# A change to a kernel

A Trainium2 kernel in Tile. Each change is traced through the code before it is run; then its result is given, and at the end why.

## The inputs

From the reference program:

~~~python
D_MODEL = 1024
BATCH = 1
SEQ = 2048
DEPTH = 1
CHUNK = 64
N_MIXERS = 3
PLE_DIM = 256
D_FF = 4 * D_MODEL
NORM_EPS = 1e-6
SSM_GROUP = 16
SSM_GROUPS = D_MODEL // SSM_GROUP
SSM_STATE = 64
DT_MIN = 1e-3
DT_MAX = 1e-1
CONV_WIDTH = 3
FOX_HEAD_DIM = 64
FOX_HEADS = D_MODEL // FOX_HEAD_DIM
Q_BLOCK = 128
N_SSM_LAYERS = len(range(0, DEPTH, N_MIXERS))
N_CONV_LAYERS = len(range(1, DEPTH, N_MIXERS))
N_FOX_LAYERS = len(range(2, DEPTH, N_MIXERS))
kernel_name = "interleaved_s5_shortconv_fox_trunk"
_drawn_inputs = setup_inputs
def setup_inputs(seed: int = 0) -> dict:
    key = jax.random.key(seed)
    ks = jax.random.split(key, 26)
    f32 = jnp.float32
    nrm = lambda k, shape, s: jax.random.normal(k, shape, f32) * s
    gain = lambda k, shape: 1.0 + 0.05 * jax.random.normal(k, shape, f32)
    ns, nc, nf = N_SSM_LAYERS, N_CONV_LAYERS, N_FOX_LAYERS
    G, P, H = SSM_GROUPS, SSM_STATE, SSM_GROUP
    lam_im_init = jnp.broadcast_to(jnp.arange(P, dtype=f32) * math.pi, (ns, G, P))
    return {
        "x": nrm(ks[0], (BATCH, SEQ, D_MODEL), 1.0),
        "p": nrm(ks[1], (DEPTH, BATCH, SEQ, PLE_DIM), 1.0),
        "norm_mix": gain(ks[2], (DEPTH, D_MODEL)),
        "norm_ffn": gain(ks[3], (DEPTH, D_MODEL)),
        "norm_ple": gain(ks[4], (DEPTH, D_MODEL)),
        "norm_final": gain(ks[5], (D_MODEL,)),
        "ssm_lam_re": -0.5 + 0.01 * jax.random.normal(ks[6], (ns, G, P), f32),
        "ssm_lam_im": lam_im_init + 0.01 * jax.random.normal(ks[7], (ns, G, P), f32),
        "ssm_log_dt": jax.random.uniform(ks[8], (ns, G), f32, math.log(DT_MIN), math.log(DT_MAX)),
        "ssm_b_re": nrm(ks[9], (ns, G, P, H), (2 * H) ** -0.5),
        "ssm_b_im": nrm(ks[10], (ns, G, P, H), (2 * H) ** -0.5),
        "ssm_c_re": nrm(ks[11], (ns, G, H, P), (2 * P) ** -0.5),
        "ssm_c_im": nrm(ks[12], (ns, G, H, P), (2 * P) ** -0.5),
        "ssm_d": nrm(ks[13], (ns, D_MODEL), 1.0),
        "ssm_w_glu": nrm(ks[14], (ns, D_MODEL, 2 * D_MODEL), D_MODEL ** -0.5),
        "conv_w_in": nrm(ks[15], (nc, D_MODEL, 3 * D_MODEL), D_MODEL ** -0.5),
        "conv_w": nrm(ks[16], (nc, CONV_WIDTH, D_MODEL), CONV_WIDTH ** -0.5),
        "conv_w_out": nrm(ks[17], (nc, D_MODEL, D_MODEL), D_MODEL ** -0.5),
        "fox_w_in": nrm(ks[18], (nf, D_MODEL, 3 * D_MODEL + FOX_HEADS), D_MODEL ** -0.5),
        "fox_b_f": 3.0 + 0.5 * jax.random.normal(ks[19], (nf, FOX_HEADS), f32),
        "fox_w_out": nrm(ks[20], (nf, D_MODEL, D_MODEL), D_MODEL ** -0.5),
        "mlp_w1": nrm(ks[21], (DEPTH, D_MODEL, D_FF), D_MODEL ** -0.5),
        "mlp_w2": nrm(ks[22], (DEPTH, D_FF, D_MODEL), D_FF ** -0.5),
        "ple_w": nrm(ks[23], (DEPTH, PLE_DIM, D_MODEL), PLE_DIM ** -0.5),
        "ple_gate_w": nrm(ks[24], (DEPTH, D_MODEL, D_MODEL), D_MODEL ** -0.5),
    }
def setup_inputs(seed=0):
    import zlib
    import numpy as np
    out = dict(_drawn_inputs(seed))
    spreads = {}
    factors = {'norm_mix': 2.73,
     'norm_ple': 26.102,
     'ssm_lam_re': 64.0,
     'ssm_log_dt': 2.669,
     'ssm_b_re': 10.042,
     'ssm_b_im': 9.838,
     'ssm_c_re': 3.74,
     'ssm_c_im': 10.011}
    for name, (base, spread) in spreads.items():
        noise = np.random.default_rng([zlib.crc32(name.encode()), seed]).standard_normal(out[name].shape)
        drawn = base * np.exp(spread * noise) if base else spread * noise
        out[name] = __import__('jax').numpy.asarray(drawn.astype(out[name].dtype))
    for name, factor in factors.items():
        out[name] = (out[name] * factor).astype(out[name].dtype)
    return out
~~~

## The kernel

This version passes the check below.

~~~python
import math
from contextlib import ExitStack
import concourse.bass as bass
import concourse.tile as tile
from concourse import mybir
from concourse.masks import make_identity
from concourse._compat import with_exitstack
F32 = mybir.dt.float32
F32R = mybir.dt.float32r
I32 = mybir.dt.int32
AF = mybir.ActivationFunctionType
ALU = mybir.AluOpType
PSUM = bass.MemoryType.PSUM
DRAM = bass.MemoryType.DRAM
P = 128
L = 2048
D = 1024
G = 64
H = 16
S = 64
T = 8
C = 128
HALF = T * C
KT = D // P
DFF = 4 * D
PLE = 256
EPS = 1e-6
NOCT = 8
MAGIC = 12582912.0
MANUAL = {mybir.EngineType.PE, mybir.EngineType.DVE, mybir.EngineType.Activation}
@with_exitstack
def trunk(
    ctx: ExitStack,
    tc: tile.TileContext,
    x: bass.AP,
    p: bass.AP,
    norm_mix: bass.AP,
    norm_ffn: bass.AP,
    norm_ple: bass.AP,
    norm_final: bass.AP,
    lam_re: bass.AP,
    lam_im: bass.AP,
    log_dt: bass.AP,
    b_re: bass.AP,
    b_im: bass.AP,
    c_re: bass.AP,
    c_im: bass.AP,
    d_skip: bass.AP,
    w_glu: bass.AP,
    w1: bass.AP,
    w2: bass.AP,
    ple_w: bass.AP,
    gate_w: bass.AP,
    out: bass.AP,
    dbg=None,
):
    nc = tc.nc
    pe, dve, act, pool, sp = nc.tensor, nc.vector, nc.scalar, nc.gpsimd, nc.sync
    def dump(name, ap):
        if dbg and name in dbg:
            sp.dma_start(out=dbg[name], in_=ap)
    xv = x[0].rearrange("(b c t) d -> b c t d", b=2, t=T)
    ov = out[0].rearrange("(b c t) d -> b c t d", b=2, t=T)
    pv = p[0, 0].rearrange("(b c t) d -> b c t d", b=2, t=T)
    def tt(o, a, b, op):
        return dve.tensor_tensor(out=o, in0=a, in1=b, op=op)
    def mul(o, a, b):
        return tt(o, a, b, ALU.mult)
    def add(o, a, b):
        return tt(o, a, b, ALU.add)
    def sub(o, a, b):
        return tt(o, a, b, ALU.subtract)
    def ts(o, a, s1, op0, s2=None, op1=None):
        if s2 is None:
            return dve.tensor_scalar(out=o, in0=a, scalar1=s1, scalar2=None, op0=op0)
        return dve.tensor_scalar(out=o, in0=a, scalar1=s1, scalar2=s2, op0=op0, op1=op1)
    def stt(o, a, s, b, op0, op1):
        return dve.scalar_tensor_tensor(out=o, in0=a, scalar=s, in1=b, op0=op0, op1=op1)
    def f32(ap):
        return ap.bitcast(F32)
    const = ctx.enter_context(tc.tile_pool(name="const", bufs=1))
    small = ctx.enter_context(tc.tile_pool(name="small", bufs=2))
    actp = ctx.enter_context(tc.tile_pool(name="actp", bufs=32))
    ps_tp = ctx.enter_context(tc.tile_pool(name="ps_tp", bufs=2, space=PSUM))
    ps_s5 = ctx.enter_context(tc.tile_pool(name="ps_s5", bufs=2, space=PSUM))
    ps_mm = ctx.enter_context(tc.tile_pool(name="ps_mm", bufs=4, space=PSUM))
    dram = ctx.enter_context(tc.tile_pool(name="dram", bufs=1, space=DRAM))
    w_d = dram.tile([NOCT, P, 8 * P], F32, name="w_d")
    v_d = dram.tile([NOCT, P, 8 * P], F32, name="v_d")
    k_d = dram.tile([G, H, 15 * H], F32, name="k_d")
    y_d = dram.tile([KT, 2, P, 512], F32, name="y_d")
    pp_d = dram.tile([2, T, P, D], F32, name="pp_d")
    ident = const.tile([P, P], F32, name="ident")
    make_identity(nc, ident)
    al = const.tile([P, 8, NOCT, 2, 2, 4], F32, name="al")
    carry = const.tile([P, 2, 32], F32, name="carry")
    dve.memset(carry, 0.0)
    g_ffn = const.tile([P, KT], F32, name="g_ffn")
    g_ple = const.tile([P, KT], F32, name="g_ple")
    def rstd_of(ss, n, name):
        v = small.tile([P, T], F32, tag="rs_v", name=f"v_{name}")[:, :n]
        ts(v, ss, 1.0 / D, ALU.mult, EPS, ALU.add)
        h = small.tile([P, T], I32, tag="rs_h", name=f"h_{name}")[:, :n]
        ts(h, v.bitcast(I32), 1, ALU.logical_shift_right)
        hf = small.tile([P, T], F32, tag="rs_f", name=f"hf_{name}")[:, :n]
        dve.tensor_copy(out=hf, in_=h)
        yi = small.tile([P, T], I32, tag="rs_i", name=f"yi_{name}")[:, :n]
        ts(yi, hf, -1.0, ALU.mult, 1597463007.0, ALU.add)
        y = yi.bitcast(F32)
        for k in range(3):
            q = small.tile([P, T], F32, tag="rs_q", name=f"q{k}_{name}")[:, :n]
            mul(q, y, y)
            stt(q, q, -0.5, v, ALU.mult, ALU.mult)
            y2 = small.tile([P, T], F32, tag=f"rs_y{k}", name=f"y{k}_{name}", bufs=4 if k == 2 else 2)[:, :n]
            stt(y2, q, 1.5, y, ALU.add, ALU.mult)
            y = y2
        return y
    def stat_loads(hb):
        tiles = []
        for t in range(T):
            for k in range(2):
                tl = actp.tile([P, 512], F32, tag="act", name=f"xld_{hb}_{t}_{k}")
                sp.dma_start(out=tl, in_=xv[hb, :, t, k * 512:(k + 1) * 512])
                tiles.append((t, k, tl))
        return tiles
    def stat_squares(hb, tiles):
        ss = small.tile([P, 2, T], F32, tag="ss", name=f"ss_{hb}")
        for t, k, tl in tiles:
            act.activation(tl, tl, AF.Square, accum_out=ss[:, k, t:t + 1])
        return ss
    def stat_rstd(hb, ss):
        s1 = small.tile([P, T], F32, tag="s1", name=f"s1_{hb}")
        add(s1, ss[:, 0], ss[:, 1])
        return rstd_of(s1[:, :], T, f"x{hb}")
    s5 = ExitStack()
    par = s5.enter_context(tc.tile_pool(name="par", bufs=1, side="right"))
    tmp = ExitStack()
    pr0 = tmp.enter_context(tc.tile_pool(name="pr0", bufs=1, side="right"))
    lamn = pr0.tile([G, 2, 2, S], F32, name="lamn")
    for d in range(2):
        sp.dma_start(out=lamn[:, 0, d], in_=lam_re[0])
        sp.dma_start(out=lamn[:, 1, d], in_=lam_im[0])
    ldt = pr0.tile([P, G], F32, name="ldt")
    sp.dma_start(out=ldt, in_=log_dt[0].partition_broadcast(P))
    bn = [pr0.tile([G, 2 * S, H], F32, name=f"bn{i}") for i in range(2)]
    cn = [pr0.tile([G, H, 2 * S], F32, name=f"cn{i}") for i in range(2)]
    for i, b in enumerate((b_re, b_im)):
        sp.dma_start(out=bn[i][:, 0:S], in_=b[0])
        pool.tensor_copy(out=bn[i][:, S:], in_=bn[i][:, 0:S])
    xs0 = stat_loads(0)
    for i, c in enumerate((c_re, c_im)):
        sp.dma_start(out=cn[i][:, :, 0:S], in_=c[0])
        pool.tensor_copy(out=cn[i][:, :, S:], in_=cn[i][:, :, 0:S])
    gmix = pr0.tile([P, D], F32, name="gmix")
    sp.dma_start(out=gmix, in_=norm_mix[0].partition_broadcast(P))
    dn = pr0.tile([H, 2, 4, 32], F32, name="dn")
    pool.memset(dn, 0.0)
    sp.dma_start(out=dn[:, 0, :, 0:H], in_=d_skip[0].rearrange("(j q h) -> j q h", q=4, h=H))
    sp.dma_start(out=dn[:, 1, :, 0:H], in_=norm_mix[0].rearrange("(j q h) -> j q h", q=4, h=H))
    gn = pr0.tile([KT, 2, P], F32, name="gn")
    sp.dma_start(out=gn[:, 0], in_=norm_ffn[0].rearrange("(k q) -> k q", q=P))
    sp.dma_start(out=gn[:, 1], in_=norm_ple[0].rearrange("(k q) -> k q", q=P))
    zpad = pr0.tile([P, KT, 7 * H], F32, name="zpad")
    pool.memset(zpad, 0.0)
    sp.dma_start(
        out=k_d[:].rearrange("(a b) h r -> (b h) a r", b=8)[:, :, 0:7 * H], in_=zpad)
    def ptile(name, shape=(P, G), dt=F32):
        return pr0.tile(list(shape), dt, name=name)
    tpl = ps_tp.tile([P, 2, G], F32, tag="tp", name="tp_lam")
    for i in range(2):
        pe.transpose(out=tpl[:, i], in_=lamn[:, i].rearrange("g d s -> g (d s)"),
                     identity=ident[0:G, 0:G])
    lam = ptile("lam", (P, 2, G))
    act.copy(lam, tpl)
    lr, li = lam[:, 0], lam[:, 1]
    tps = ps_tp.tile([P, 64], F32, tag="tp", name="tp_small")
    pe.transpose(out=tps[:, 0:16], in_=dn[:, 0].rearrange("j q h -> j (q h)"), identity=ident[0:H, 0:H])
    pe.transpose(out=tps[:, 16:32], in_=dn[:, 1].rearrange("j q h -> j (q h)"), identity=ident[0:H, 0:H])
    pe.transpose(out=tps[:, 32:40], in_=gn[:, 0], identity=ident[0:KT, 0:KT])
    pe.transpose(out=tps[:, 40:48], in_=gn[:, 1], identity=ident[0:KT, 0:KT])
    act.copy(g_ffn, tps[:, 32:40])
    act.copy(g_ple, tps[:, 40:48])
    dm = ptile("dm", (P, 2, H))
    act.copy(dm, tps[:, 0:32].rearrange("p (a b) -> p a b", a=2))
    dl = ptile("dl", (P, H))
    mul(dl, dm[:, 0], dm[:, 1])
    mask16 = ptile("mask16", (P, H))
    add(mask16, ident[:, 0:16], ident[:, 32:48])
    add(mask16, mask16, ident[:, 64:80])
    add(mask16, mask16, ident[:, 96:112])
    dg = par.tile([P, H, H], F32, name="dg")
    mul(dg, dl[:].unsqueeze(2).broadcast_to([P, H, H]), mask16[:].unsqueeze(1).broadcast_to([P, H, H]))
    LOG2E = 1.4426950408889634
    LN2_HI = 0.693145751953125
    LN2_LO = 1.4286067653301404e-06
    def exp_of(o, a, name):
        xc = ptile(f"xc_{name}")
        ts(xc, a, -87.0, ALU.max, 88.5, ALU.min)
        t = ptile(f"t_{name}")
        ts(t, xc, LOG2E, ALU.mult, MAGIC + 127.0, ALU.add)
        n = ptile(f"n_{name}")
        ts(n, t, MAGIC + 127.0, ALU.subtract)
        r = ptile(f"r_{name}")
        stt(r, n, -LN2_HI, xc, ALU.mult, ALU.add)
        stt(r, n, -LN2_LO, r, ALU.mult, ALU.add)
        q = ptile(f"q_{name}")
        ts(q, r, 1.0 / 5040, ALU.mult)
        for k in range(6, 0, -1):
            stt(q, q, 1.0 / math.factorial(k), r, ALU.add, ALU.mult)
        e = ptile(f"e_{name}", dt=I32)
        ts(e, t[:].bitcast(I32), 0x1FF, ALU.bitwise_and, 23, ALU.logical_shift_left)
        stt(o, q, 1.0, e[:].bitcast(F32), ALU.add, ALU.mult)
    dt = ptile("dt")
    exp_of(dt, ldt, "dt")
    th = ptile("th")
    mul(th, li, dt)
    la = ptile("la")
    mul(la, lr, dt)
    mag = ptile("mag")
    exp_of(mag, la, "mag")
    t_sc = ptile("t_sc")
    ts(t_sc, th, 2.0 / math.pi, ALU.mult, MAGIC, ALU.add)
    n_sc = ptile("n_sc")
    ts(n_sc, t_sc, MAGIC, ALU.subtract)
    r_sc = ptile("r_sc")
    stt(r_sc, n_sc, -1.5703125, th, ALU.mult, ALU.add)
    stt(r_sc, n_sc, -4.837512969970703e-4, r_sc, ALU.mult, ALU.add)
    stt(r_sc, n_sc, -7.549789948768648e-8, r_sc, ALU.mult, ALU.add)
    z_sc = ptile("z_sc")
    mul(z_sc, r_sc, r_sc)
    sn = ptile("sn")
    ts(sn, z_sc, -1.9515295891e-4, ALU.mult, 8.3321608736e-3, ALU.add)
    mul(sn, sn, z_sc)
    stt(sn, sn, -1.6666654611e-1, z_sc, ALU.add, ALU.mult)
    mul(sn, sn, r_sc)
    add(sn, sn, r_sc)
    cs = ptile("cs")
    ts(cs, z_sc, 2.443315711809948e-5, ALU.mult, -1.388731625493765e-3, ALU.add)
    mul(cs, cs, z_sc)
    stt(cs, cs, 4.166664568298827e-2, z_sc, ALU.add, ALU.mult)
    stt(cs, cs, -0.5, z_sc, ALU.add, ALU.mult)
    ts(cs, cs, 1.0, ALU.add)
    qi = ptile("qi", dt=I32)
    fo = ptile("fo")
    go = ptile("go")
    ts(qi, t_sc[:].bitcast(I32), 1, ALU.bitwise_and)
    dve.tensor_copy(out=fo, in_=qi)
    ts(go, fo, -1.0, ALU.mult, 1.0, ALU.add)
    t_c1 = ptile("t_c1")
    ts(t_c1, t_sc, 1.0, ALU.add)
    sg = []
    for i, src in enumerate((t_sc, t_c1)):
        si = ptile(f"si{i}", dt=I32)
        ts(si, src[:].bitcast(I32), 2, ALU.bitwise_and)
        sf = ptile(f"sf{i}")
        dve.tensor_copy(out=sf, in_=si)
        sm = ptile(f"sm{i}")
        ts(sm, sf, -1.0, ALU.mult, 1.0, ALU.add)
        sgm = ptile(f"sgm{i}")
        mul(sgm, sm, mag)
        sg.append(sgm)
    pw_r = par.tile([P, 9, G], F32, name="pw_r")
    pw_i = par.tile([P, 9, G], F32, name="pw_i")
    pool.memset(pw_r[:, 0], 1.0)
    pool.memset(pw_i[:, 0], 0.0)
    a_r, a_i = pw_r[:, 1], pw_i[:, 1]
    u1, u2, u3, u4 = ptile("u1"), ptile("u2"), ptile("u3"), ptile("u4")
    mul(u1, sn, go)
    mul(u2, cs, fo)
    mul(u3, cs, go)
    mul(u4, sn, fo)
    add(u1, u1, u2)
    add(u3, u3, u4)
    mul(a_i, u1, sg[0])
    mul(a_r, u3, sg[1])
    nr = ptile("nr")
    ts(nr, a_r, -1.0, ALU.add)
    dn1, dn2, rden = ptile("dn1"), ptile("dn2"), ptile("rden")
    mul(dn1, lr, lr)
    mul(dn2, li, li)
    add(dn1, dn1, dn2)
    dve.reciprocal(out=rden, in_=dn1)
    m1, m2, m3, m4 = ptile("m1"), ptile("m2"), ptile("m3"), ptile("m4")
    mul(m1, nr, lr)
    mul(m2, a_i, li)
    mul(m3, a_i, lr)
    mul(m4, nr, li)
    add(m1, m1, m2)
    sub(m3, m3, m4)
    c1, c2 = ptile("c1"), ptile("c2")
    mul(c1[0:S], m1[0:S], rden[0:S])
    mul(c1[S:P], m3[S:P], rden[S:P])
    stt(c2[0:S], m3[0:S], -1.0, rden[0:S], ALU.mult, ALU.mult)
    mul(c2[S:P], m1[S:P], rden[S:P])
    z1 = par.tile([P, G + 1, H], F32, name="z1")
    z2 = par.tile([P, G, H], F32, name="z2")
    y1 = par.tile([P, G, H], F32, name="y1")
    y2 = par.tile([P, G, H], F32, name="y2")
    zt = pr0.tile([P, G, H], F32, name="zt")
    zm = z1[:, 0:G]
    pool.memset(z1[:, G], 0.0)
    def dup_t(src_of, i, hh):
        ps = ps_mm.tile([P, 8, G], F32, tag="mm", name=f"bc_{i}_{hh}")
        for h in range(8):
            pe.transpose(out=ps[:, h], in_=src_of(hh * 8 + h), identity=ident[0:G, 0:G])
        return ps[:].rearrange("p h g -> p g h")
    for i, (cc, dst) in enumerate(((c1, zm), (c2, zt))):
        for hh in range(2):
            ps = dup_t(lambda h: bn[i][:, :, h], i, hh)
            hs = slice(hh * 8, hh * 8 + 8)
            mul(dst[:, :, hs], cc[:].unsqueeze(2).broadcast_to([P, G, 8]), ps)
    add(zm, zm, zt)
    mul(zm, zm, gmix[:].rearrange("p (g h) -> p g h", h=H))
    act.activation(z2[0:S], z1[S:P, 0:G], AF.Copy, scale=-1.0)
    act.activation(z2[S:P], z1[0:S, 0:G], AF.Copy)
    for hh in range(2):
        hs = slice(hh * 8, hh * 8 + 8)
        ps = dup_t(lambda h: cn[0][:, h, :], 2, hh)
        act.activation(y1[0:S, :, hs], ps[0:S], AF.Copy)
        act.activation(y2[S:P, :, hs], ps[S:P], AF.Copy, scale=-1.0)
        ps = dup_t(lambda h: cn[1][:, h, :], 3, hh)
        act.activation(y1[S:P, :, hs], ps[S:P], AF.Copy, scale=-1.0)
        act.activation(y2[0:S, :, hs], ps[0:S], AF.Copy, scale=-1.0)
    for lo, n in ((1, 1), (2, 2), (4, 4)):
        q1 = pr0.tile([P, 4, G], F32, tag="q1", name=f"q1_{lo}", bufs=2)[:, :n]
        q2 = pr0.tile([P, 4, G], F32, tag="q2", name=f"q2_{lo}", bufs=2)[:, :n]
        q3 = pr0.tile([P, 4, G], F32, tag="q3", name=f"q3_{lo}", bufs=2)[:, :n]
        q4 = pr0.tile([P, 4, G], F32, tag="q4", name=f"q4_{lo}", bufs=2)[:, :n]
        ar, ai = pw_r[:, 1:n + 1], pw_i[:, 1:n + 1]
        br = pw_r[:, lo:lo + 1].broadcast_to([P, n, G])
        bi = pw_i[:, lo:lo + 1].broadcast_to([P, n, G])
        mul(q1, ar, br)
        mul(q2, ai, bi)
        mul(q3, ar, bi)
        mul(q4, ai, br)
        sub(pw_r[:, lo + 1:lo + 1 + n], q1, q2)
        add(pw_i[:, lo + 1:lo + 1 + n], q3, q4)
    def pair(k, kind, r):
        return al[:, k, :, kind, r]
    sq = [small.tile([P, NOCT, 4], F32, name=f"sq{i}", bufs=1) for i in range(2)]
    for e in range(2):
        ls = slice(e * S, e * S + S)
        pr = pw_r[ls, 8].rearrange("p (o i e) -> p e o i", e=2, i=4)[:, e]
        pi = pw_i[ls, 8].rearrange("p (o i e) -> p e o i", e=2, i=4)[:, e]
        pool.tensor_copy(out=pair(0, 0, 0)[ls], in_=pr)
        pool.tensor_copy(out=pair(0, 1, 0)[ls], in_=pi)
    for k in range(8):
        r, i_ = pair(k, 0, 0), pair(k, 1, 0)
        pool.tensor_copy(out=pair(k, 0, 1), in_=r)
        pool.tensor_scalar(out=pair(k, 1, 1), in0=i_, scalar1=-1.0, scalar2=None, op0=ALU.mult)
        if k < 7:
            pool.tensor_tensor(out=sq[0], in0=r, in1=r, op=ALU.mult)
            pool.tensor_tensor(out=sq[1], in0=i_, in1=i_, op=ALU.mult)
            pool.tensor_tensor(out=pair(k + 1, 0, 0), in0=sq[0], in1=sq[1], op=ALU.subtract)
            pool.tensor_tensor(out=sq[0], in0=r, in1=i_, op=ALU.mult)
            pool.tensor_scalar(out=pair(k + 1, 1, 0), in0=sq[0], scalar1=2.0, scalar2=None, op0=ALU.mult)
    tmp.close()
    class Octet:
        def __init__(self, o, hb, sb, nb, rstd, sink):
            self.o, self.hb, self.sb, self.nb, self.rstd, self.sink = o, hb, sb, nb, rstd, sink
            self.g0, self.nm = 8 * o, f"{hb}_{o}"
        def tile(self, name, shape, tag=None):
            tag = tag or name
            return self.sb.tile(list(shape), F32, tag=tag, name=f"{name}_{self.nm}", bufs=self.nb.get(tag, 1))
        def norm(self):
            o = self.o
            xl = self.tile("xl", (P, T, P))
            sp.dma_start(out=xl, in_=xv[self.hb, :, :, o * P:(o + 1) * P])
            self.xn = self.tile("xn", (P, 8, T, H))
            for t in range(T):
                act.activation(self.xn[:, :, t], xl[:, t].rearrange("p (g h) -> p g h", h=H), AF.Copy,
                               scale=self.rstd[:, t:t + 1])
            if self.hb:
                self.wm = self.tile("wm", (P, 8, P))
                sp.dma_start(out=self.wm[:].rearrange("p g m -> p (g m)"), in_=w_d[o])
        def turn(self):
            self.u = self.tile("u", (P, 8, C))
            for k in range(2):
                ps = ps_tp.tile([P, 4, C], F32, tag="tp", name=f"tpu_{self.nm}_{k}")
                for j in range(4):
                    pe.transpose(out=ps[:, j], in_=self.xn[:, 4 * k + j].rearrange("p t h -> p (t h)"),
                                 identity=ident)
                act.copy(self.u[:, 4 * k:4 * k + 4], ps)
        def powers(self, pw, sl):
            return pw[:, sl, self.g0:self.g0 + 8].rearrange("p k g -> p g k").unsqueeze(3).broadcast_to([P, 8, 8, H])
        def spread(self, z):
            return z[:, self.g0:self.g0 + 8].unsqueeze(2).broadcast_to([P, 8, 8, H])
        def make_w(self):
            rv = slice(7, None, -1)
            gm = self.tile("gm", (P, 8, 8, H))
            ga = self.tile("ga", (P, 8, 8, H))
            mul(gm, self.powers(pw_r, rv), self.spread(z1))
            mul(ga, self.powers(pw_i, rv), self.spread(z2))
            add(gm, gm, ga)
            self.gm = gm
        def turn_w(self):
            gm = self.gm
            self.wm = self.tile("wm", (P, 8, P))
            for k in range(2):
                ps = ps_tp.tile([P, 4, P], F32, tag="tp", name=f"tpw_{self.nm}_{k}")
                for j in range(4):
                    pe.transpose(out=ps[:, j], in_=gm[:, 4 * k + j].rearrange("p s h -> p (s h)"),
                                 identity=ident)
                act.copy(self.wm[:, 4 * k:4 * k + 4], ps)
            sp.dma_start(out=w_d[self.o], in_=self.wm[:].rearrange("p g m -> p (g m)"))
        def make_v(self):
            o, g0 = self.o, self.g0
            self.vm = vm = self.tile("vm", (P, 8, 8, H))
            if self.hb:
                sp.dma_start(out=vm[:].rearrange("p g k h -> p (g k h)"), in_=v_d[o])
            else:
                va = self.tile("va", (P, 8, 8, H), tag="ga")
                mul(vm, self.powers(pw_r, slice(1, 9)), self.spread(y1))
                mul(va, self.powers(pw_i, slice(1, 9)), self.spread(y2))
                add(vm, vm, va)
                sp.dma_start(out=v_d[o], in_=vm[:].rearrange("p g k h -> p (g k h)"))
        def make_k(self):
            o, g0 = self.o, self.g0
            if self.hb == 0:
                vm = self.vm
                kp = ps_mm.tile([P, 2, P], F32, tag="mm", name=f"kp_{self.nm}")
                for j in range(2):
                    for q in range(4):
                        g = g0 + 4 * j + q
                        lhs = z1[:, g:g + 2].rearrange("p g h -> p (g h)")
                        qs = slice(32 * q, 32 * q + 32)
                        pe.matmul(out=kp[qs, j, 0:H], lhsT=lhs, rhs=y1[:, g], start=True, stop=True,
                                  tile_position=(0, 32 * q))
                        pe.matmul(out=kp[qs, j, H:P], lhsT=lhs,
                                  rhs=vm[:, 4 * j + q, 0:7].rearrange("p k h -> p (k h)"), start=True, stop=True,
                                  tile_position=(0, 32 * q))
                kt = self.tile("kt", (P, 2, P))
                act.copy(kt, kp)
                add(kt[:, :, 0:H], kt[:, :, 0:H], dg[:, 2 * o:2 * o + 2])
                for q in range(4):
                    sp.dma_start(
                        out=k_d[g0:g0 + 8].rearrange("(j q) h r -> q h j r", q=4)[q, :, :, 7 * H:],
                        in_=kt[32 * q:32 * q + H])
            self.mm = self.tile("mm", (P, 8, P))
            for s in range(T):
                sp.dma_start(
                    out=self.mm[s * H:(s + 1) * H],
                    in_=k_d[g0:g0 + 8].rearrange("g h r -> h g r")[:, :, (7 - s) * H:(7 - s) * H + P])
        def sums(self):
            self.xs = self.tile("xs", (P, 2, 4, C))
            sr = [ps_s5.tile([P, 4, C], F32, tag="s5", name=f"s{c}_{self.nm}") for c in range(2)]
            for c in range(2):
                for i in range(4):
                    for e in range(2):
                        pe.matmul(out=sr[c][e * S:(e + 1) * S, i], lhsT=self.wm[:, 2 * i + e, c * S:(c + 1) * S],
                                  rhs=self.u[:, 2 * i + e], start=True, stop=True)
                act.copy(self.xs[:, c], sr[c])
        def scan(self):
            xs, o, i0 = self.xs, self.o, 4 * self.o
            self.es = es = self.tile("es", (P, 2, 4, C))
            tm = self.tile("tm", (P, 16 * (C // 2)))
            def amul(k, src, n):
                t_ = tm[:, :16 * n].rearrange("p (a n) -> p a n", n=n)
                a_ = al[:, k, o].rearrange("p a r i -> p (a r i)").unsqueeze(2).broadcast_to([P, 16, n])
                s_ = src.rearrange("p r i c -> p (r i) c").unsqueeze(1).broadcast_to([P, 2, 8, n])
                mul(t_, a_, s_)
                t4 = tm[:, :16 * n].rearrange("p (a r i n) -> p a r i n", a=2, r=2, i=4)
                return t4[:, 0], t4[:, 1, ::-1]
            for k in range(6 if self.hb else 7):
                l = 1 << k
                t1, t2 = amul(k, xs[:, :, :, l - 1::2 * l], C // (2 * l))
                yield
                dst = xs[:, :, :, 2 * l - 1::2 * l]
                add(dst, dst, t1)
                yield
                add(dst, dst, t2)
                yield
            e0 = es[:, :, :, 0:1]
            cr = carry[:, :, i0:i0 + 4].unsqueeze(3)
            pool.tensor_copy(out=e0, in_=cr)
            if self.hb == 0:
                pool.tensor_copy(out=cr, in_=xs[:, :, :, C - 1:C])
            for k in range(6, -1, -1):
                l = 1 << k
                t1, t2 = amul(k, es[:, :, :, 0::2 * l], C // (2 * l))
                yield
                dst = es[:, :, :, l::2 * l]
                add(dst, t1, xs[:, :, :, l - 1::2 * l])
                yield
                add(dst, dst, t2)
                yield
        def stack(self):
            xs, es = self.xs, self.es
            dd = xs[:].rearrange("p r i c -> p (r i c)").rearrange("p (i e c) -> p i e c", i=4, e=2)
            for e in range(2):
                for c in range(2):
                    act.copy(dd[c * S:(c + 1) * S, :, e], es[e * S:(e + 1) * S, c])
            self.dd = dd.rearrange("p i e c -> p (i e) c")
        def outs(self):
            self.ym = self.tile("ym", (P, T, P), tag="xn" if self.hb else "ym")
            for k in range(2):
                ps = ps_mm.tile([P, 4, T, H], F32, tag="mm", name=f"y_{self.nm}_{k}")
                for j in range(4):
                    gl = 4 * k + j
                    o_ = ps[:, j].rearrange("p t h -> p (t h)")
                    pe.matmul(out=o_, lhsT=self.dd[:, gl], rhs=self.vm[:, gl].rearrange("p k h -> p (k h)"),
                              start=True, stop=False)
                    pe.matmul(out=o_, lhsT=self.u[:, gl], rhs=self.mm[:, gl], start=False, stop=True)
                act.activation(self.ym[:, :, 64 * k:64 * k + 64].rearrange("p t (g h) -> p g t h", h=H), ps,
                               AF.Gelu_apprx_tanh)
        def back(self):
            for k in range(2):
                ps = ps_tp.tile([P, 4, C], F32, tag="tp", name=f"tpy_{self.nm}_{k}")
                for j in range(4):
                    pe.transpose(out=ps[:, j], in_=self.ym[:, 4 * k + j], identity=ident)
                self.sink(self.o, k, ps[:].rearrange("p t c -> p (t c)"))
    def together(gens):
        gens = list(gens)
        while gens:
            gens = [g for g in gens if next(g, StopIteration) is not StopIteration]
    ah, al_ = {}, {}
    def new_act(kt, th, nm):
        ah[kt, th] = actp.tile([P, 512], F32R, tag="act", name=f"ah_{nm}_{kt}_{th}")
        al_[kt, th] = actp.tile([P, 512], F32R, tag="act", name=f"al_{nm}_{kt}_{th}")
        return ah[kt, th], al_[kt, th]
    def split(h_, l_, src):
        act.copy(h_, src)
        sub(l_, src, f32(h_))
    def sink0(kt, th, ps):
        h_, l_ = new_act(kt, th, "y0")
        split(h_[:], l_[:], ps)
    class Ple:
        wh, wl = {}, {}
        def __init__(self, hb, th):
            self.hb, self.th, self.nm = hb, th, f"{hb}_{th}"
        @classmethod
        def weights(cls):
            for k in range(2):
                for dh in range(2):
                    raw = actp.tile([P, 512], F32, tag="act", name=f"plw_{k}_{dh}")
                    sp.dma_start(out=raw, in_=ple_w[0, k * P:(k + 1) * P, dh * 512:(dh + 1) * 512])
                    cls.wh[k, dh] = actp.tile([P, 512], F32R, tag="act", name=f"plwh_{k}_{dh}")
                    cls.wl[k, dh] = actp.tile([P, 512], F32R, tag="act", name=f"plwl_{k}_{dh}")
                    split(cls.wh[k, dh][:], cls.wl[k, dh][:], raw)
        def load(self):
            self.pl = [actp.tile([P, 2, PLE], F32, tag="act", name=f"pl_{self.nm}_{j}") for j in range(2)]
            for j in range(2):
                sp.dma_start(out=self.pl[j], in_=pv[self.hb, :, 4 * self.th + 2 * j:4 * self.th + 2 * j + 2])
        def turn(self):
            self.h, self.lo = [], []
            for k in range(2):
                ps = ps_mm.tile([P, 4, C], F32, tag="mm", name=f"tpp_{self.nm}_{k}")
                for t in range(4):
                    pe.transpose(out=ps[:, t], in_=self.pl[t // 2][:, t % 2, k * P:(k + 1) * P], identity=ident)
                h_ = actp.tile([P, 512], F32R, tag="act", name=f"ph_{self.nm}_{k}")
                f_ = actp.tile([P, 512], F32, tag="act", name=f"pf_{self.nm}_{k}")
                pf = ps[:].rearrange("p t c -> p (t c)")
                act.copy(h_, pf)
                act.copy(f_, pf)
                self.h.append(h_)
                self.lo.append(f_)
        def rest(self):
            for k in range(2):
                l_ = actp.tile([P, 512], F32R, tag="act", name=f"plo_{self.nm}_{k}")
                sub(l_, self.lo[k], f32(self.h[k][:]))
                self.lo[k] = l_
        def product(self):
            wh, wl = self.wh, self.wl
            for t in range(4):
                cs_ = slice(t * C, t * C + C)
                for dh in range(2):
                    ps = ps_mm.tile([P, 512], F32, tag="mm", name=f"pp_{self.nm}_{t}_{dh}")
                    for k in range(2):
                        pe.matmul(out=ps, lhsT=self.h[k][:, cs_], rhs=wh[k, dh], start=k == 0, stop=False)
                        pe.matmul(out=ps, lhsT=self.h[k][:, cs_], rhs=wl[k, dh], start=False, stop=False)
                        pe.matmul(out=ps, lhsT=self.lo[k][:, cs_], rhs=wh[k, dh], start=False, stop=k == 1)
                    o_ = sp0.tile([P, 512], F32, tag="po", name=f"po_{self.nm}_{t}_{dh}", bufs=2)
                    act.copy(o_, ps)
                    sp.dma_start(out=pp_d[self.hb, 4 * self.th + t, :, dh * 512:(dh + 1) * 512], in_=o_)
    sp0 = s5.enter_context(tc.tile_pool(name="s5p", bufs=1, side="right"))
    nb0 = dict(u=4, vm=4, mm=3, xs=4, es=2, tm=2, xl=2)
    NP = NOCT // 2
    ples = [Ple(j // 2, j % 2) for j in range(4)]
    with tc.manual_schedule(engines=MANUAL):
        rs0 = stat_rstd(0, stat_squares(0, xs0))
        octs = [Octet(o, 0, sp0, nb0, rs0, sink0) for o in range(NOCT)]
        pairs = [octs[2 * k:2 * k + 2] for k in range(NP)]
        def each(k, *names):
            if 0 <= k < NP:
                for name in names:
                    for q in pairs[k]:
                        getattr(q, name)()
        for q in pairs[0]:
            q.make_w()
            q.norm()
            q.turn()
            q.turn_w()
            q.sums()
        Ple.weights()
        xs1 = stat_loads(1)
        for k in range(NP + 1):
            each(k - 1, "stack", "outs")
            each(k, "make_v")
            if k + 1 < NP:
                pairs[k + 1][0].make_w()
            each(k - 1, "back")
            each(k, "make_k")
            each(k + 1, "norm", "turn")
            if k + 1 < NP:
                pairs[k + 1][0].turn_w()
                pairs[k + 1][1].make_w()
                pairs[k + 1][1].turn_w()
            each(k + 1, "sums")
            for j in (2 * k - 2, 2 * k - 1):
                if 0 <= j < 4:
                    ples[j].product()
            for j in (2 * k, 2 * k + 1):
                if j < 4:
                    ples[j].load()
                    ples[j].turn()
            if k == 0:
                ss1 = stat_squares(1, xs1)
            if k < NP:
                together(q.scan() for q in pairs[k])
            if k == 0:
                rs1 = stat_rstd(1, ss1)
            for j in (2 * k, 2 * k + 1):
                if j < 4:
                    ples[j].rest()
    dump("ah", f32(ah[0, 0][:]))
    dump("al", f32(al_[0, 0][:]))
    s5.close()
    if dbg:
        return
    xp = ctx.enter_context(tc.tile_pool(name="xp", bufs=8, reuse_waits="tile"))
    rawp = ctx.enter_context(tc.tile_pool(name="rawp", bufs=3, side="right", reuse_waits="tile"))
    wp = ctx.enter_context(tc.tile_pool(name="wp", bufs=22, side="right", reuse_waits="tile"))
    tp_ = ctx.enter_context(tc.tile_pool(name="tp_", bufs=3, reuse_waits="tile"))
    xt = {}
    def load_x(hb):
        for t in range(T):
            xt[hb, t] = xp.tile([P, D], F32, tag="x", name=f"x{hb}_{t}")
            sp.dma_start(out=xt[hb, t], in_=xv[hb, :, t])
    load_x(0)
    def tmp_tile(nm, n=512):
        return tp_.tile([P, 512], F32, tag="t", name=nm)[:, :n]
    def weight(srcs, nm):
        raw = rawp.tile([P, 512], F32, tag="raw", name=f"raw_{nm}")
        w = 512 // len(srcs)
        for i, src in enumerate(srcs):
            sp.dma_start(out=raw[:, i * w:(i + 1) * w] if len(src.shape) == 2
                         else raw[:].rearrange("p (a b) -> p a b", a=src.shape[1]), in_=src)
        h_ = wp.tile([P, 512], F32R, tag="w", name=f"wh_{nm}")
        l_ = wp.tile([P, 512], F32R, tag="w", name=f"wl_{nm}")
        split(h_[:], l_[:], raw)
        return h_, l_
    def mm3(ps, lh, ll, rh, rl, first, last):
        pe.matmul(out=ps, lhsT=lh, rhs=rh, start=first, stop=False)
        pe.matmul(out=ps, lhsT=lh, rhs=rl, start=False, stop=False)
        pe.matmul(out=ps, lhsT=ll, rhs=rh, start=False, stop=last)
    def half_rstd(hb, th, nm):
        ss = small.tile([P, 2, 4], F32, tag="ss2", name=f"ss_{nm}")
        for t in range(4):
            for k in range(2):
                junk = tmp_tile(f"jk_{nm}_{t}_{k}")
                act.activation(junk, xt[hb, 4 * th + t][:, k * 512:(k + 1) * 512], AF.Square,
                               accum_out=ss[:, k, t:t + 1])
        s1 = small.tile([P, 4], F32, tag="ss1", name=f"s1_{nm}")
        add(s1, ss[:, 0], ss[:, 1])
        return rstd_of(s1[:, :], 4, nm)
    def transposed(hb, th, gain, nm):
        for k in range(KT):
            ps = ps_tp.tile([P, 4, C], F32, tag="tp", name=f"tpx_{nm}_{k}_{th}")
            for t in range(4):
                pe.transpose(out=ps[:, t], in_=xt[hb, 4 * th + t][:, k * P:(k + 1) * P], identity=ident)
            h_, l_ = new_act(k, th, nm)
            pf = ps[:].rearrange("p t c -> p (t c)")
            act.activation(h_, pf, AF.Copy, scale=gain[:, k:k + 1])
            stt(l_, pf, gain[:, k:k + 1], f32(h_[:]), ALU.mult, ALU.subtract)
    def glu(hb, between, mid=lambda: None):
        wv = w_glu[0].rearrange("(k q) (s m) -> k q s m", q=P, s=2)
        def piece(blk, k):
            return weight([wv[k, :, :, blk * 256:blk * 256 + 256]], f"glu_{hb}_{blk}_{k}")
        def finish_step(blk, t, ps):
            sg_ = tmp_tile(f"sg_{hb}_{blk}_{t}", 256)
            act.activation(sg_, ps[:, 1], AF.Tanh, scale=0.5)
            m_ = tmp_tile(f"gm_{hb}_{blk}_{t}", 256)
            stt(m_, sg_, 1.0, ps[:, 0], ALU.add, ALU.mult)
            xd = xt[hb, t][:, blk * 256:blk * 256 + 256]
            stt(xd, m_, 0.5, xd, ALU.mult, ALU.add)
        last = None
        wt = [piece(0, k) for k in range(KT)]
        mid()
        for blk in range(4):
            nxt = []
            for t in range(T):
                between(0)
                ps = ps_mm.tile([P, 2, 256], F32, tag="mm", name=f"glu_{hb}_{blk}_{t}")
                pf = ps[:].rearrange("p s m -> p (s m)")
                cs_ = slice((t % 4) * C, (t % 4) * C + C)
                for k in range(KT):
                    mm3(pf, ah[k, t // 4][:, cs_], al_[k, t // 4][:, cs_], wt[k][0], wt[k][1], k == 0, k == KT - 1)
                if last:
                    finish_step(*last)
                last = blk, t, ps
                between(1)
                if blk < 3:
                    ks = (t,) if t < 3 else range(3, KT) if t == T - 1 else ()
                    nxt += [piece(blk + 1, k) for k in ks]
            wt = nxt
        finish_step(*last)
    def mlp(hb, ap_):
        for th in range(2):
            transposed(hb, th, g_ffn, f"f{hb}")
        rs2 = []
        for th in range(2):
            r = half_rstd(hb, th, f"f{hb}_{th}")
            r2 = small.tile([P, 4], F32, tag="r2", name=f"r2_{hb}_{th}", bufs=4)
            mul(r2, r, r)
            rs2.append(r2)
        NG = DFF // 256
        def up(g):
            at = {}
            wt = [weight([w1[0, 2 * k * P:2 * (k + 1) * P, g * 256:(g + 1) * 256].rearrange("(a q) f -> q a f", q=P)],
                         f"w1_{hb}_{g}_{k}") for k in range(KT // 2)]
            for f in range(2):
                for th in range(2):
                    ps = ps_mm.tile([P, 512], F32, tag="mm", name=f"up_{hb}_{g}_{f}_{th}")
                    for k in range(KT):
                        o_ = (k % 2) * 256 + f * P
                        wh_, wl_ = (w[:, o_:o_ + P] for w in wt[k // 2])
                        mm3(ps, wh_, wl_, ah[k, th], al_[k, th], k == 0, k == KT - 1)
                    r = ap_.tile([P, 512], F32, tag="ra", name=f"r_{hb}_{g}_{f}_{th}", bufs=4)
                    act.activation(r, ps, AF.Relu)
                    a_ = ap_.tile([P, 512], F32, tag="ra", name=f"a_{hb}_{g}_{f}_{th}", bufs=4)
                    stt(a_, ps, 0.0, r, ALU.max, ALU.mult)
                    h_ = ap_.tile([P, 512], F32R, tag="at", name=f"ath_{hb}_{g}_{f}_{th}")
                    l_ = ap_.tile([P, 512], F32R, tag="at", name=f"atl_{hb}_{g}_{f}_{th}")
                    split(h_[:], l_[:], a_)
                    at[f, th] = h_, l_
            return at
        def down(g, at):
            wt = {(f, dh): weight([w2[0, g * 256 + f * P:g * 256 + (f + 1) * P, dh * 512:(dh + 1) * 512]],
                                  f"w2_{hb}_{g}_{f}_{dh}") for dh in range(2) for f in range(2)}
            for t in range(T):
                cs_ = slice((t % 4) * C, (t % 4) * C + C)
                for dh in range(2):
                    ps = ps_mm.tile([P, 512], F32, tag="mm", name=f"dn_{hb}_{g}_{t}_{dh}")
                    for f in range(2):
                        h_, l_ = at[f, t // 4]
                        mm3(ps, h_[:, cs_], l_[:, cs_], wt[f, dh][0], wt[f, dh][1], f == 0, f == 1)
                    xd = xt[hb, t][:, dh * 512:(dh + 1) * 512]
                    stt(xd, ps, rs2[t // 4][:, t % 4:t % 4 + 1], xd, ALU.mult, ALU.add)
        prev = up(0)
        for g in range(NG):
            nxt = up(g + 1) if g + 1 < NG else None
            down(g, prev)
            prev = nxt
    def gate(hb, ap_):
        rs3 = []
        for th in range(2):
            transposed(hb, th, g_ple, f"g{hb}")
            r = half_rstd(hb, th, f"g{hb}_{th}")
            r2 = small.tile([P, 4], F32, tag="r2", name=f"r3_{hb}_{th}", bufs=4)
            ts(r2, r, 0.5, ALU.mult)
            rs3.append(r2)
        for dh in range(2):
            wt = [weight([gate_w[0, k * P:(k + 1) * P, dh * 512:(dh + 1) * 512]], f"gw_{hb}_{dh}_{k}")
                  for k in range(KT)]
            for t in range(T):
                cs_ = slice((t % 4) * C, (t % 4) * C + C)
                pp = ap_.tile([P, 512], F32, tag="at", name=f"ppl_{hb}_{dh}_{t}")
                sp.dma_start(out=pp, in_=pp_d[hb, t, :, dh * 512:(dh + 1) * 512])
                ps = ps_mm.tile([P, 512], F32, tag="mm", name=f"gt_{hb}_{dh}_{t}")
                for k in range(KT):
                    mm3(ps, ah[k, t // 4][:, cs_], al_[k, t // 4][:, cs_], wt[k][0], wt[k][1], k == 0, k == KT - 1)
                sg_ = tmp_tile(f"gs_{hb}_{dh}_{t}")
                act.activation(sg_, ps, AF.Tanh, scale=rs3[t // 4][:, t % 4:t % 4 + 1])
                stt(pp, sg_, 1.0, pp, ALU.add, ALU.mult)
                xd = xt[hb, t][:, dh * 512:(dh + 1) * 512]
                stt(xd, pp, 0.5, xd, ALU.mult, ALU.add)
                if dh == 1:
                    finish(hb, t)
    def finish(hb, t):
        xd = xt[hb, t]
        ss = small.tile([P, 2], F32, tag="ss3", name=f"ss_o{hb}_{t}")
        for k in range(2):
            junk = tmp_tile(f"jk_o{hb}_{t}_{k}")
            act.activation(junk, xd[:, k * 512:(k + 1) * 512], AF.Square, accum_out=ss[:, k:k + 1])
        s1 = small.tile([P, 1], F32, tag="s13", name=f"s1_o{hb}_{t}")
        add(s1, ss[:, 0:1], ss[:, 1:2])
        r = rstd_of(s1[:, :], 1, f"o{hb}_{t}")
        for k in range(2):
            ks = slice(k * 512, (k + 1) * 512)
            stt(xd[:, ks], xd[:, ks], r[:, 0:1], g_fin[:, ks], ALU.mult, ALU.mult)
            sp.dma_start(out=ov[hb, :, t, ks], in_=xd[:, ks])
    sb1 = ExitStack()
    sp1 = sb1.enter_context(tc.tile_pool(name="s5q", bufs=1, reuse_waits="tile"))
    def sink1(kt, th, ps):
        st = sp1.tile([P, 512], F32, tag="st", name=f"st_{kt}_{th}", bufs=2)
        act.copy(st, ps)
        sp.dma_start(out=y_d[kt, th], in_=st)
    nb1 = dict(u=2, xs=2)
    o1 = [Octet(o, 1, sp1, nb1, rs1, sink1) for o in range(NOCT)]
    plan = {}
    def scan_part(o, n):
        if not hasattr(o1[o], "gen"):
            o1[o].gen = o1[o].scan()
        for _ in range(n):
            next(o1[o].gen, None)
    for o in range(NOCT):
        b_ = 1 + 13 * o // 4
        for at_, ph_, what in ((b_ - 1, 1, "norm"), (b_, 0, "turn"), (b_ + 1, 0, "sums"), (b_ + 1, 1, "make_v"),
                               (b_ + 1, 1, "make_k"), (b_ + 1, 1, 13), (b_ + 2, 1, 13), (b_ + 3, 1, 99),
                               (b_ + 3, 1, "stack"), (b_ + 5, 0, "outs"), (b_ + 5, 1, "back")):
            plan.setdefault((at_, ph_), []).append((o, what))
    step = [0]
    def mixer1(ph_):
        for o, what in plan.get((step[0], ph_), []):
            if isinstance(what, int):
                scan_part(o, what)
            else:
                getattr(o1[o], what)()
        step[0] += ph_
    with tc.manual_schedule(engines=MANUAL):
        glu(0, mixer1)
        while step[0] <= max(plan)[0]:
            mixer1(0)
            mixer1(1)
    sb1.close()
    ap_ = ctx.enter_context(tc.tile_pool(name="ap_", bufs=16, reuse_waits="tile"))
    g_fin = ap_.tile([P, D], F32, name="g_fin", bufs=1)
    sp.dma_start(out=g_fin, in_=norm_final.partition_broadcast(P))
    mlp(0, ap_)
    gate(0, ap_)
    load_x(1)
    def load_y(th):
        for k in range(KT):
            raw = rawp.tile([P, 512], F32, tag="raw", name=f"raw_y_{k}_{th}")
            sp.dma_start(out=raw, in_=y_d[k, th])
            h_, l_ = new_act(k, th, "y1")
            split(h_[:], l_[:], raw)
    load_y(0)
    glu(1, lambda ph_: None, lambda: load_y(1))
    mlp(1, ap_)
    gate(1, ap_)
_INS = ['x', 'p', 'norm_mix', 'norm_ffn', 'norm_ple', 'norm_final', 'ssm_lam_re', 'ssm_lam_im',
        'ssm_log_dt', 'ssm_b_re', 'ssm_b_im', 'ssm_c_re', 'ssm_c_im', 'ssm_d', 'ssm_w_glu',
        'mlp_w1', 'mlp_w2', 'ple_w', 'ple_gate_w']
_OUTS = [((1, 2048, 1024), 'float32')]
def kernel(**inputs):
    import numpy as _np
    import concourse.bacc as _bacc
    import concourse.tile as _tile
    from concourse import mybir as _mybir
    from concourse.bass_utils import run_bass_kernel_spmd as _run
    nc = _bacc.Bacc("TRN2", target_bir_lowering=False, num_devices=1)
    arrays, args = {}, []
    for name in _INS:
        a = _np.ascontiguousarray(inputs[name])
        arrays[f"in_{name}_dram"] = a
        args.append(nc.dram_tensor(f"in_{name}_dram", a.shape, _mybir.dt.from_np(a.dtype), kind="ExternalInput").ap())
    for i, (shape, dtype) in enumerate(_OUTS):
        dt = _mybir.dt.from_np(_np.dtype(dtype))
        args.append(nc.dram_tensor(f"out_{i}_dram", shape, dt, kind="ExternalOutput").ap())
    with _tile.TileContext(nc) as tc:
        trunk(tc, *args)
    r = _run(nc, [arrays], core_ids=[0])
    return r.results[0]["out_0_dram"]
~~~

## The check

Each version is built for the chip and then run in the instruction-level simulator with its race detector on. The run must end, and the outputs must be finite and agree with the reference within bounds. A version can fail by a data race, a semaphore race, a deadlock, NaN or inf, wrong values, a read of memory that it has not written, or a refusal by the build. The simulator fills memory that was never written with NaN and refuses most reads of bytes that still belong to an earlier tile. Tile gives a tile its slot at its first write; tiles of one tag take their slots in the order in which the code first writes them, while other ready work may be reordered; a deadlock over slots is found when the kernel is built.

## Change 1, to the kernel above

~~~diff
--- before.py
+++ after.py
@@ -146,11 +146,11 @@
     cn = [pr0.tile([G, H, 2 * S], F32, name=f"cn{i}") for i in range(2)]
     for i, b in enumerate((b_re, b_im)):
         sp.dma_start(out=bn[i][:, 0:S], in_=b[0])
-        pool.tensor_copy(out=bn[i][:, S:], in_=bn[i][:, 0:S])
+        act.copy(bn[i][:, S:], bn[i][:, 0:S])
     xs0 = stat_loads(0)
     for i, c in enumerate((c_re, c_im)):
         sp.dma_start(out=cn[i][:, :, 0:S], in_=c[0])
-        pool.tensor_copy(out=cn[i][:, :, S:], in_=cn[i][:, :, 0:S])
+        act.copy(cn[i][:, :, S:], cn[i][:, :, 0:S])
     gmix = pr0.tile([P, D], F32, name="gmix")
     sp.dma_start(out=gmix, in_=norm_mix[0].partition_broadcast(P))
     dn = pr0.tile([H, 2, 4, 32], F32, name="dn")
@@ -573,7 +573,7 @@
                     act.copy(o_, ps)
                     sp.dma_start(out=pp_d[self.hb, 4 * self.th + t, :, dh * 512:(dh + 1) * 512], in_=o_)
     sp0 = s5.enter_context(tc.tile_pool(name="s5p", bufs=1, side="right"))
-    nb0 = dict(u=4, vm=4, mm=3, xs=4, es=2, tm=2, xl=2)
+    nb0 = dict(u=4, vm=4, mm=3, xs=4, es=2, tm=2, wm=2, kt=2, ym=2)
     NP = NOCT // 2
     ples = [Ple(j // 2, j % 2) for j in range(4)]
     with tc.manual_schedule(engines=MANUAL):
@@ -585,43 +585,51 @@
                 for name in names:
                     for q in pairs[k]:
                         getattr(q, name)()
-        for q in pairs[0]:
-            q.make_w()
-            q.norm()
-            q.turn()
-            q.turn_w()
-            q.sums()
+        pairs[0][0].make_w()
+        pairs[0][0].norm()
+        pairs[0][0].turn_w()
+        pairs[0][0].turn()
+        pairs[0][1].make_w()
+        pairs[0][0].sums()
+        pairs[0][1].norm()
+        pairs[0][1].turn_w()
+        pairs[0][1].turn()
+        pairs[0][1].sums()
         Ple.weights()
         xs1 = stat_loads(1)
         for k in range(NP + 1):
-            each(k - 1, "stack", "outs")
+            each(k - 1, "stack")
+            more = k + 1 < NP
+            if more:
+                pairs[k + 1][0].make_w()
+            if k:
+                pairs[k - 1][0].outs()
+            if more:
+                pairs[k + 1][0].turn_w()
+            if k:
+                pairs[k - 1][1].outs()
             each(k, "make_v")
-            if k + 1 < NP:
-                pairs[k + 1][0].make_w()
+            if more:
+                pairs[k + 1][1].make_w()
             each(k - 1, "back")
             each(k, "make_k")
-            each(k + 1, "norm", "turn")
-            if k + 1 < NP:
-                pairs[k + 1][0].turn_w()
-                pairs[k + 1][1].make_w()
+            if more:
                 pairs[k + 1][1].turn_w()
-            each(k + 1, "sums")
-            for j in (2 * k - 2, 2 * k - 1):
-                if 0 <= j < 4:
-                    ples[j].product()
-            for j in (2 * k, 2 * k + 1):
-                if j < 4:
-                    ples[j].load()
-                    ples[j].turn()
+            js = (2 * k, 2 * k + 1) if k < 2 else ()
             if k == 0:
                 ss1 = stat_squares(1, xs1)
+            for j in js:
+                ples[j].load()
+                ples[j].turn()
+            for j in js:
+                ples[j].rest()
+            each(k + 1, "norm", "turn", "sums")
+            for j in js:
+                ples[j].product()
             if k < NP:
                 together(q.scan() for q in pairs[k])
             if k == 0:
                 rs1 = stat_rstd(1, ss1)
-            for j in (2 * k, 2 * k + 1):
-                if j < 4:
-                    ples[j].rest()
     dump("ah", f32(ah[0, 0][:]))
     dump("al", f32(al_[0, 0][:]))
     s5.close()
~~~

### Trace

1. The diff, in order.
   - Parameter loads: the four copies that duplicate `bn[i]` and `cn[i]` move from `pool.tensor_copy` to `act.copy`. They touch [64, 64, 16] and [64, 16, 64] fp32 halves in SBUF.
   - `nb0`: `xl` goes 2→1, and `wm`, `kt`, `ym` go 1→2.
   - Prologue for pair 0: per octet, `turn_w` comes before `turn`. The second `make_w` sits before the first `sums`.
   - Main loop: `make_w`, `turn_w` and `outs` interleave (tags `gm`, `ga`, `wm`, `ym`, `tp`, `mm`). `norm`, `turn`, `sums` move later.
   - Ple: `load`, `turn`, `rest`, `product` all fall in one trip, k = 0 and 1 (`act` tag, `po`, `pp_d`). `stat_squares(1, xs1)` moves ahead of them.

2. Are the new copies legal, and are their sources written? `act.copy(bn[i][:, S:], bn[i][:, 0:S])` has partitions from dim 0, fp32, SBUF to SBUF. The source is the DMA on the preceding line, and the destination is the other half of the same tile. ScalarE may read and write SBUF. Tile adds the DMA-to-Act wait and the Act-to-PE wait before `dup_t`. They are traced before the manual block, so its fixed Act order holds them behind no norm or square. Closed.

3. Does the space fit? Bytes per partition in the first phase:
   - `const`: 512 + 4096 + 256 + 64 = 4928.
   - `small`, at 32-byte slots: 1408, with the later tags included.
   - `actp`: 32 × 2048 = 65536.
   - `par`: 1024 + 4608 + 4160 + 12288 = 22080.
   - `sp0` 4096-byte slots: u 4, vm 4, mm 3, xs 4, es 2, tm 2, wm 2, ym 2, and xl, xn, gm, ga one each, so 27, or 110592. With `kt` 2048 and `po` 4096 that is 116736.

   The sum is 210688, up 5120 from before. The limit is about 208 KiB, or about 212,800, which leaves about 2,100. The unchanged second phase is an independent witness: 71872 + `xp` 32768 + `tp_` 6144 + `rawp` 6144 + `wp` 45056 + `sp1` (11 × 4096 + 4096 = 49152) = 211136. That larger total already builds, so 210688 fits.

4. Does `gm`, with one slot, close a cycle between DVE and PE? In trip k the DVE order is `make_w` q0, `make_v`, `make_w` q1, the `back` subtractions, the `kt` add, `rest`, scans. The PE order is `outs` q0, `turn_w` q0, `outs` q1, `back`, `make_k`, `turn_w` q1. `make_w` q1 waits for the transposes of `turn_w` q0, which need only `outs` q0 before them. That needs `stack` on Act and the previous trip's scan. `va` shares tag `ga`, whose users are all on DVE in written order. No edge leads forward.

5. Is `wm` overwritten while live? At k = 0, `pairs[1][0].turn_w()` takes the slot of octet 0, whose `sums` ran in the prologue and whose `w_d` store Tile awaits. Octet 3 takes octet 1's. At k = 1, octets 4 and 5 take those of 2 and 3, whose `sums` ran in trip 0. At k = 2, octets 6 and 7 follow 4 and 5 alike. Both tiles of a pair are live before `sums`, and there are two slots.

6. `xn` and `xl` have one slot, and `each(k + 1, "norm", "turn", "sums")` writes norm q0, norm q1, turn q0, turn q1. Can norm q1 on Act block for ever? It waits for the PE reads of `xn` q0. Those are eight transposes into two `tp` tiles. Both `tp` slots were last used by `turn_w` q1, whose Act copies precede norm q0. PE's Ple turns before them need `mm` slots that earlier Act copies release. So both groups run before Act reaches the `u` copy, and norm q1 proceeds. The single `xl` only makes the q1 load wait for norm q0, an earlier Act instruction.

7. Tag `act`, 32 slots, is the tight one.
   - Prologue: `xs0` 16, freed by the first squares. Weights hold 8 after their raws go.
   - k = 0: 8 + `xs1` 16 = 24. Squares now precede the copies of the Ple `turn` on Act, so the 16 free. Ple 0 and 1 then need at most 4 `pl` + 4 `h` + 4 `f` + 4 `lo` = 16, so 24.
   - k = 1: `back` of pair 0 adds 8. With weights 8 and Ple 2 and 3 at most 16, the peak is 32, even counting `pl` as never freed. The Ple 0 and 1 tiles end with the PE products of trip 0.
   - k = 2: weights are gone, `ah`/`al` hold 16; k = 3: 24; k = 4: 32.

   No allocation needs a thirty-third slot.

8. Is `lo` right when `product` reads it? `rest` replaces `self.lo[k]` with the F32R residual, and `product` follows `rest` in the same trip. `js` is (0, 1), then (2, 3), so every `pp_d` plane is written. `rest` on DVE waits on Act's copies; the products wait on `rest`; neither waits on the scans behind them.

9. Other live ranges. `u`: in trip k, `outs` of pair k−1 precedes `turn` of pair k+1, so four tiles suffice. `xs`: likewise, four. `vm` and `mm`: `outs` of k−1 precedes `make_v` and `make_k` of k. `es`: `stack` reads both before the next scan. `ym` has two slots for the two `outs`, both read by `back`. `kt` is stored before its slot returns.

10. Loop ends. At k = 0, `if k:` skips `outs`. At k = 3 `more` is false, and `outs` of pair 2, `make_v` and `make_k` of pair 3 still run. At k = 4 both `outs` and `back` of pair 3 run, giving `ah` for kt 6 and 7. `ss1` is set at k = 0 before `stat_rstd(1, ss1)`.

11. PSUM: `back` puts an Act copy and a DVE subtract on one `tp` bank, but the subtract reads `h_` and so follows the copy. The new interleaving of `outs` and `turn_w` uses tags `mm` and `tp`, hence different banks. The Trainium skill's page "PSUM — Partial Sum Buffer" makes two engines on one bank and quadrant the hazard; separate tiles keep separate banks here.

12. Forecast: the arithmetic is the same operations reordered. The riskiest new access is the Ple burst at k = 1, which reaches exactly 32 `act` slots; it is closed by the trip 0 products and by `for j in js: ples[j].product()` ending the weights before the next `back`. A pass is expected, with a small residue for a slot cycle.

Verdict before the run: it passes the check (chance of passing: 90 in 100).

### Result

The version passed the check.

## Why change 1 passed

A near version deadlocked:

~~~text
DeadlockException: Deadlock detected!
Tile es_0_2_1571 (needed by I-1617, InstTensorCopy from kernel.py::475) is waiting for a slot of tag 'es' of pool 's5p' (bufs=2); all of that tag's slots are held by es_0_0_950, es_0_1_953.
Tile xl_0_4_1321 (needed by I-1322, InstDMACopy from kernel.py::368) is waiting for a slot of tag 'xl' of pool 's5p' (bufs=2); all of that tag's slots are held by xl_0_2_843, xl_0_3_854.
Tile wm_0_3_829 (needed by I-835, InstTensorCopy from kernel.py::404) is waiting for a slot of tag 'wm' of pool 's5p' (bufs=1); all of that tag's slots are held by wm_0_2_732.
[cut]
~~~

From that version to this one:

~~~diff
--- before.py
+++ after.py
@@ -574,5 +574,5 @@
                     sp.dma_start(out=pp_d[self.hb, 4 * self.th + t, :, dh * 512:(dh + 1) * 512], in_=o_)
     sp0 = s5.enter_context(tc.tile_pool(name="s5p", bufs=1, side="right"))
-    nb0 = dict(u=4, vm=4, mm=3, xs=4, es=2, tm=2, xl=2, kt=2, ym=2)
+    nb0 = dict(u=4, vm=4, mm=3, xs=4, es=2, tm=2, wm=2, kt=2, ym=2)
     NP = NOCT // 2
     ples = [Ple(j // 2, j % 2) for j in range(4)]
@@ -616,5 +616,7 @@
             if more:
                 pairs[k + 1][1].turn_w()
-            js = (2 * k - 2, 2 * k - 1) if k in (1, 2) else ()
+            js = (2 * k, 2 * k + 1) if k < 2 else ()
+            if k == 0:
+                ss1 = stat_squares(1, xs1)
             for j in js:
                 ples[j].load()
@@ -625,6 +627,4 @@
             for j in js:
                 ples[j].product()
-            if k == 0:
-                ss1 = stat_squares(1, xs1)
             if k < NP:
                 together(q.scan() for q in pairs[k])
~~~

The place most easily broken is tag `wm`. In the loop both `turn_w` calls of pair k + 1 now come before `each(k + 1, "norm", "turn", "sums")`, so both `wm` tiles are live at once. `wm=2` in `nb0` gives each a slot.

The near version left `wm` at one slot. Its message says `wm_0_3_829`, needed by I-835, waits for the slot held by `wm_0_2_732`. That slot is freed only after octet 2's `sums`. Those matmuls read `self.u`, which `act.copy(self.u[...], ps)` in `turn` writes, and that copy stands behind octet 3's `act.copy(self.wm[...], ps)` in Act's manual order. This closes the cycle. The waits on `xl` and `es` are likely knock-ons: the `norm` reads and `stack` copies also stand behind the blocked Act copy.

The starting kernel also had one `wm` slot and both `turn_w` calls before `sums`. There `norm` and `turn` came first, so `u` was already written. Two `tp` slots let PE pass octet 3's transposes and finish octet 2's `sums`, releasing `wm`. Moving `turn` later removed that protection, and `wm=2` replaces it.

The rule, from the code and the message: in a manually ordered engine, a tile's slot wait must not precede work that its holder's last reader needs.

The trace in hindsight. The forecast was right. Step 5 decided it: "Both tiles of a pair are live before `sums`, and there are two slots." It did not spell out the Act cycle that one slot would cause, and step 12 ranked the `act` burst as riskier. Recounted: 27 slots of 4096 bytes, 116736 bytes in `sp0`, 210688 in all, about 2,100 below the limit of about 212,800; the second phase gives 211136; tag `act` peaks at 32. The pass settles the open doubts on space, on the one-slot `xl` and `xn` of step 6, and on the 32-slot peak of step 7, for the build and simulator; no chip run is shown.

To carry over. When a manual schedule moves the work that feeds a tile's last reader behind the next tile of the same tag, count the tiles live at once and check that the tag's `bufs` covers them, since an earlier order may have managed with fewer slots.
